# A change to a kernel

A Trainium2 kernel in Tile. Each change is traced through the code before it is run; then its result is given, and at the end why.

## The inputs

From the reference program:

~~~python
D_MODEL = 1024
BATCH = 1
SEQ = 512
DEPTH = 2
N_A = DEPTH // 2
N_B = DEPTH - N_A
CONV_WIDTH = 31
N_HEADS = 8
HEAD_DIM = 64
V_DIM = 2 * HEAD_DIM
QK_WIDTH = 2 * N_HEADS * HEAD_DIM
V_WIDTH = N_HEADS * V_DIM
N_BUCKETS = 32
MAX_DISTANCE = 128
Q_BLOCK = 128
N_EXPERTS = 16
N_GROUPS = 4
EXPERTS_PER_GROUP = N_EXPERTS // N_GROUPS
TOP_K = 2
D_EXPERT = 512
ALPHA = (2.0 * DEPTH) ** 0.25
BETA = (8.0 * DEPTH) ** -0.25
LN_EPS = 1e-5
kernel_name = "yoco_conformer_diffattn_grouped_moe"
_drawn_inputs = setup_inputs
def setup_inputs(seed: int = 0) -> dict:
    key = jax.random.key(seed)
    ks = jax.random.split(key, 32)
    nrm = jax.random.normal
    D, f32 = D_MODEL, jnp.float32
    w_kv_k = nrm(ks[9], (D, QK_WIDTH), f32) * D ** -0.5
    w_kv_v = nrm(ks[10], (D, V_WIDTH), f32) * D ** -0.5 * BETA
    return {
        "x": nrm(ks[0], (BATCH, SEQ, D), f32),
        "a_w_pw1": nrm(ks[1], (N_A, D, 2 * D), f32) * D ** -0.5,
        "a_b_pw1": 0.02 * nrm(ks[2], (N_A, 2 * D), f32),
        "a_w_dw": nrm(ks[3], (N_A, CONV_WIDTH, D), f32) * CONV_WIDTH ** -0.5,
        "a_b_dw": 0.02 * nrm(ks[4], (N_A, D), f32),
        "a_ln_g": 1.0 + 0.02 * nrm(ks[5], (N_A, D), f32),
        "a_ln_b": 0.02 * nrm(ks[6], (N_A, D), f32),
        "a_w_pw2": nrm(ks[7], (N_A, D, D), f32) * D ** -0.5 * BETA,
        "a_b_pw2": 0.02 * nrm(ks[8], (N_A, D), f32),
        "w_kv": jnp.concatenate([w_kv_k, w_kv_v], axis=1),
        "b_w_q": nrm(ks[11], (N_B, D, QK_WIDTH), f32) * D ** -0.5,
        "b_lambda": 0.1 * nrm(ks[12], (N_B, 4, HEAD_DIM), f32),
        "b_subln_g": 1.0 + 0.02 * nrm(ks[13], (N_B, V_DIM), f32),
        "b_w_o": nrm(ks[14], (N_B, V_WIDTH, D), f32) * V_WIDTH ** -0.5 * BETA,
        "rel_bias": 0.5 * nrm(ks[15], (N_BUCKETS, N_HEADS), f32),
        "ln_mix_g": 1.0 + 0.02 * nrm(ks[16], (DEPTH, D), f32),
        "ln_mix_b": 0.02 * nrm(ks[17], (DEPTH, D), f32),
        "ln_ffn_g": 1.0 + 0.02 * nrm(ks[18], (DEPTH, D), f32),
        "ln_ffn_b": 0.02 * nrm(ks[19], (DEPTH, D), f32),
        "router_w": nrm(ks[20], (D, N_EXPERTS), f32) * D ** -0.5,
        "router_bias": 0.01 * nrm(ks[21], (N_EXPERTS,), f32),
        "moe_w_gate": nrm(ks[22], (DEPTH, N_EXPERTS, D, D_EXPERT), f32) * D ** -0.5,
        "moe_w_up": nrm(ks[23], (DEPTH, N_EXPERTS, D, D_EXPERT), f32) * D ** -0.5,
        "moe_w_down": nrm(ks[24], (DEPTH, N_EXPERTS, D_EXPERT, D), f32) * D_EXPERT ** -0.5 * BETA,
    }
def setup_inputs(seed=0):
    import zlib
    import numpy as np
    out = dict(_drawn_inputs(seed))
    spreads = {}
    factors = {'a_b_pw1': 3.638, 'b_subln_g': 4.482}
    for name, (base, spread) in spreads.items():
        noise = np.random.default_rng([zlib.crc32(name.encode()), seed]).standard_normal(out[name].shape)
        drawn = base * np.exp(spread * noise) if base else spread * noise
        out[name] = __import__('jax').numpy.asarray(drawn.astype(out[name].dtype))
    for name, factor in factors.items():
        out[name] = (out[name] * factor).astype(out[name].dtype)
    return out
~~~

## The kernel

This version passes the check below. Parts that the changes do not touch are left out, as marked.

~~~python
import itertools
import math
from contextlib import ExitStack
import numpy as np
import concourse.bass as bass
import concourse.tile as tile
from concourse import mybir
from concourse._compat import with_exitstack
F32 = mybir.dt.float32
F32R = mybir.dt.float32r
F16 = mybir.dt.float16
I32 = mybir.dt.int32
# ... lines 13 to 19 left out
D = 1024
T = 512
NT = T // P
KC = D // P
TAPS = 31
HEADS = 8
E = 16
# ... lines 27 to 47 left out
PRI = dict(x=0, w1=1, diag=1, prod=2, add=3, turn=3, w2=4, bp2=5, gw=5, conv=5, tiny=1, hh=1)
# ... lines 49 to 78 left out
class Plan:
# ... lines 80 to 82 left out
    def add(self, eng, cost, fn, reads=(), writes=(), prio=0):
        i = len(self.todo)
        after = set()
# ... lines 86 to 93 left out
        self.todo.append((eng, cost, fn, after, (prio, i)))
    def run(self):
# ... lines 96 to 98 left out
        for i, t in enumerate(self.todo):
            for j in t[3]:
                users[j].append(i)
        begin = [0.0] * n
        free, ready = {}, [i for i in range(n) if not missing[i]]
        self.log = []
        while ready:
# ... lines 106 to 109 left out
            self.log.append((at, cost, eng, prio))
            if eng != "NONE":
                free[eng] = at + cost
            for j in users[i]:
# ... lines 114 to 117 left out
                if not missing[j]:
                    ready.append(j)
# ... lines 120 to 122 left out
        self.tiles = tiles
# ... lines 124 to 135 left out
        self.buf, self.at = buf, 0
# ... lines 137 to 142 left out
def trunk(ctx: ExitStack, tc, x, a_w_pw1, a_b_pw1, a_w_dw, a_b_dw, a_ln_g, a_ln_b, a_w_pw2, a_b_pw2,
          w_kv, b_w_q, b_lambda, b_subln_g, b_w_o, rel_bias,
          ln_mix_g, ln_mix_b, ln_ffn_g, ln_ffn_b,
          router_w, router_bias, moe_w_gate, moe_w_up, moe_w_down, cst, relhot, out):
# ... lines 147 to 152 left out
    cp = ctx.enter_context(tc.tile_pool(name="cp", bufs=1))
    ring = ctx.enter_context(tc.tile_pool(name="ring", bufs=1, reuse_waits="tile"))
# ... lines 155 to 175 left out
    def load(src, shape, queue=None):
        queue = queue or S
        way = ways[-1]
        way.append(way.pop(0))
# ... lines 180 to 194 left out
    def slots(pool):
        out = []
        for t in ("hi", "lo"):
            near = [ring.tile([P, 1024], F32R, tag=t, name=nm(t), bufs=4) for _ in range(4)]
            far = [pool.tile([P, 2048], F32, tag="c", name=nm(t), bufs=4).bitcast(F32R) for _ in range(2)]
            out.append([near[0:2], near[2:4]] + [[f[:, 0:1024], f[:, 1024:2048]] for f in far])
# ... lines 201 to 209 left out
    def mm3(acc, sh, sl, mh, ml, first, last):
        PE.matmul(acc, sh, mh, start=first, stop=False)
# ... lines 212 to 246 left out
    def layer_norm(r, g_bc, b_bc, eps=EPS, between=None):
# ... lines 248 to 254 left out
        if between:
            between(mv, rs)
# ... lines 257 to 339 left out
    def rows_of(ix, pad, ips):
        V.tensor_scalar(pad, ips, 0.0, 4096.0, op0=ALU.is_equal, op1=ALU.mult)
        V.scalar_tensor_tensor(ix, ips, -1.0, pad, op0=ALU.add, op1=ALU.add)
# ... lines 343 to 364 left out
                    PE.matmul(ips, late["oh1"][:, c], tidp[:, c:c + 1], start=(c == 0), stop=(c == NT - 1))
            plan.add("PE", .2, find, [("oh1", c) for c in range(NT)], [("pc", "ips")], 0)
            R["ix1"] = t4("ix1", [P, 1], I32)
            plan.add("DVE", .2, lambda: rows_of(R["ix1"], t4("pad1", [P, 1]), ips), [("pc", "ips")], ["ix1"])
            for h in range(2):
                ks = slice(4 * h, 4 * h + 4)
                split_tasks(plan, *(Later(lambda i=i, ks=ks: R["xT0"][:, i, ks]) for i in range(2)), banks[h][0], 512,
                            ("xT0", 0, h), ("xT0", 1, h), [banks[h][1], "xT0"])
    def route_gates(R):
        g, m1 = R["o1"], t4("gm1", [P, NT, 1])
        V.tensor_tensor(g, R["aff"], R["msk"], op=ALU.mult)
        V.tensor_reduce(m1, g, axis=AX.X, op=ALU.add)
        V.reciprocal(m1, m1)
        V.tensor_scalar(m1, m1, 1.0 / ALPHA, None, op0=ALU.mult)
        V.tensor_tensor(g, g, m1.to_broadcast([P, NT, E]), op=ALU.mult)
        gp = t4("gp", [P, NT, E, 3], F16)
        V.tensor_copy(gp[:, :, :, 0], g)
        for k in (1, 2):
            V.tensor_tensor(g, g, gp[:, :, :, k - 1], op=ALU.subtract)
            V.tensor_scalar(g, g, 4096.0, None, op0=ALU.mult)
            V.tensor_copy(gp[:, :, :, k], g)
        R["gp"] = gp
        cnt = R["cnt"]
        nb = t4("nb", [P, E])
        nb2 = t4("nb2", [P, E])
        V.tensor_scalar(nb, cnt, float(P), None, op0=ALU.is_gt)
        for k in (2, 3):
            V.tensor_scalar(nb2, cnt, float(k * P), None, op0=ALU.is_gt)
            V.tensor_tensor(nb, nb, nb2, op=ALU.add)
        nx = t4("nx", [P, 1])
        V.tensor_reduce(nx, nb, axis=AX.X, op=ALU.add)
        nxi = t4("nxi", [P, 1], I32)
        V.tensor_copy(nxi, nx)
        R["nb"], R["nxi"] = nb, nxi
    def raw_pool(side=None):
        return tc.tile_pool(name=nm("raw"), bufs=1, reuse_waits="tile", **({"side": side} if side else {}))
    def moe(l, R, xsrc, ydst, more, order, pre, ahead):
        with ExitStack() as st:
            mp = st.enter_context(tc.tile_pool(name=f"moe{l}", bufs=2, reuse_waits="tile"))
            ways.append([*order[2:4], order[-1], *order[4:], *order[:2]])
            st.callback(ways.pop)
            xg_bufs = {}
            def onehot(pcol):
                oh = mp.tile([P, NT, P], F16, tag="oh", name=nm("oh"), bufs=3)
                V.tensor_tensor(oh, iota1[:, None, :].to_broadcast([P, NT, P]),
                                pcol.to_broadcast([P, NT, P]), op=ALU.is_equal)
                return oh
            def slot_rows(ips, n):
                pad = mp.tile([P, 4], F32, tag="pad", name=nm("pad"))
                ix = mp.tile([P, 4], I32, tag="ix", name=nm("ix"), bufs=8)
                rows_of(ix[:, :n], pad[:, :n], ips)
                return ix
            def slot_gates(gps, n):
                sg = mp.tile([P, 4], F32, tag="sgate", name=nm("sgate"), bufs=8)
                t = mp.tile([P, 4], F32, tag="sgt", name=nm("sgt"))
                V.tensor_scalar(t[:, :n], gps[:, :, 2], 2.0 ** -24, None, op0=ALU.mult)
                V.scalar_tensor_tensor(t[:, :n], gps[:, :, 1], 2.0 ** -12, t[:, :n], op0=ALU.mult, op1=ALU.add)
                V.tensor_tensor(sg[:, :n], t[:, :n], gps[:, :, 0], op=ALU.add)
                return sg
            def gather(ixcol, i):
                if i % 3 not in xg_bufs:
                    xg_bufs[i % 3] = mp.tile([P, D], F32, name=f"xg{i}_{l}", bufs=1)
                    G.memset(xg_bufs[i % 3], 0.0)
                xg = xg_bufs[i % 3]
                G.indirect_dma_start(out=xg, out_offset=None, in_=xsrc[:, :],
                                     in_offset=bass.IndirectOffsetOnAxis(ap=ixcol, axis=0),
                                     bounds_check=T - 1, oob_is_err=False)
                return xg
            def transposed(xg):
                xh = mp.tile([P, KC, P], F32R, tag="xgh", name=nm("xgh"))
                xl = mp.tile([P, KC, P], F32R, tag="xgl", name=nm("xgl"))
                transpose_tokens(lambda h, pt: split(xh[:, 4 * h:4 * h + 4], xl[:, 4 * h:4 * h + 4], pt), xg, True)
                return xh, xl
            def halves_in(w, get=piece):
                if isinstance(w, list):
                    return [r if isinstance(r, list) else parts(r) for r in w]
                v = w.rearrange("(p j) f -> p j f", j=KC)
                return [get(v[:, 4 * h:4 * h + 4], [P, 4, F]) for h in range(2)]
            def halves_out(w):
                if isinstance(w, list):
                    return [parts(r.rearrange("p a b -> p (a b)").rearrange("p (j d) -> p j d", j=2)) for r in w]
                v = w.rearrange("(p j) d -> p j d", j=4)
                return [piece(v[:, 2 * h:2 * h + 2], [P, 2, D]) for h in range(2)]
            def project(xh, xl, w):
                acc = bank([P, F])
                for h in range(2):
                    for j in range(4):
                        k = 4 * h + j
                        wh, wl = w[h][j // 2]
                        mm3(acc, xh[:, k], xl[:, k], wh[:, j % 2], wl[:, j % 2], k == 0, k == KC - 1)
                return acc
            def gated(w, xT):
                g = project(*xT, halves_in(w))
                sg = mp.tile([P, F], F32, tag="sg", name=nm("sg"), bufs=1)
                A.activation(sg, g, AF.Silu)
                return sg
            def product(w, xT, sg):
                u = project(*xT, halves_in(w))
                hh = mp.tile([P, F], F32, tag="hh", name=nm("hh"), bufs=1)
                V.tensor_tensor(hh, sg, u, op=ALU.mult)
                return hh
            def expert_out(wd, hh, ixcol, gcol):
                hT = mp.tile([P, 4, P], F32R, tag="hTh", name=nm("hTh"), bufs=1)
                hL = mp.tile([P, 4, P], F32R, tag="hTl", name=nm("hTl"), bufs=1)
                hv = hh.rearrange("t (p j) -> t j p", j=4)
                pt = tbank([P, 4, P])
                for j in range(4):
                    PE.transpose(pt[:, j], hv[:, j], ident)
                split(hT, hL, pt)
                wdp = halves_out(wd)
                y = mp.tile([P, D], F32, tag="y", name=nm("y"), bufs=3)
                accs = [bank([P, 512]) for _ in range(2)]
                for h in range(2):
                    for j in range(2):
                        wh, wl = wdp[h][j]
                        k = 2 * h + j
                        for n in range(2):
                            c = slice(n * 512, (n + 1) * 512)
                            mm3(accs[n], hT[:, k], hL[:, k], wh[:, 0, c], wl[:, 0, c], k == 0, k == 3)
                for n in range(2):
                    gated_sum = A.activation(y[:, n * 512:(n + 1) * 512], accs[n], AF.Copy, scale=gcol).ins
                G.indirect_dma_start(out=ydst[:, :], out_offset=bass.IndirectOffsetOnAxis(ap=ixcol, axis=0),
                                     in_=y, in_offset=None, bounds_check=T - 1, oob_is_err=False,
                                     compute_op=ALU.add)
                return gated_sum
            rows, gate = {}, {}
            def find_rows(es, ohs):
                ips = tbank([P, len(es)])
                for k, e in enumerate(es):
                    ohs[e] = onehot(R["pos"][:, :, e:e + 1])
                    for b in range(NT):
                        PE.matmul(ips[:, k:k + 1], ohs[e][:, b], tidp[:, b:b + 1], start=(b == 0), stop=(b == NT - 1))
                t = slot_rows(ips, len(es))
                for k, e in enumerate(es):
                    rows[e] = t[:, k:k + 1]
            def find_gates(es, ohs):
                gps = tbank([P, len(es), 3])
                for k, e in enumerate(es):
                    for b in range(NT):
                        PE.matmul(gps[:, k], ohs[e][:, b], R["gp"][:, b, e], start=(b == 0), stop=(b == NT - 1))
                t = slot_gates(gps, len(es))
                for k, e in enumerate(es):
                    gate[e] = t[:, k:k + 1]
            xT, ohs = {}, {}
            def extra_block(j):
                def t(name, shape, dt=F32):
                    return mp.tile(shape, dt, tag=name, name=nm(name), bufs=1)
                nb = R["nb"]
                pre3 = t("pre3", [P, E, E])
                V.tensor_tensor(pre3, cs[:, C_T16 - P:C_T16 - P + E * E].rearrange("p (a b) -> p a b", a=E),
                                nb[:, None, :].to_broadcast([P, E, E]), op=ALU.mult)
                pre = t("pre", [P, E])
                V.tensor_reduce(pre, pre3, axis=AX.X, op=ALU.add)
                pin = t("pin", [P, E])
                V.tensor_tensor(pin, pre, nb, op=ALU.add)
                s1 = t("ovs1", [P, E])
                V.tensor_scalar(s1, pre, float(j), None, op0=ALU.is_le)
                hot = t("ovhot", [P, E])
                V.scalar_tensor_tensor(hot, pin, float(j), s1, op0=ALU.is_gt, op1=ALU.mult)
                ev = t("ovev", [P, 1])
                V.tensor_tensor(s1, hot, eidx, op=ALU.mult)
                V.tensor_reduce(ev, s1, axis=AX.X, op=ALU.add)
                ei = t("ovei", [P, 1], I32)
                V.tensor_copy(ei, ev)
                er = nc.values_load(ei[0:1, 0:1], engines=(ET.SP,), min_val=0, max_val=E - 1)
                V.tensor_scalar(s1, pre, -float(P), float(P * (j + 1)), op0=ALU.mult, op1=ALU.add)
                V.tensor_tensor(s1, s1, hot, op=ALU.mult)
                off = t("ovoff", [P, 1])
                V.tensor_reduce(off, s1, axis=AX.X, op=ALU.add)
                hot_b = hot[:, None, :].to_broadcast([P, NT, E])
                w3 = t("ovw3", [P, NT, E])
                pj = t("ovpj", [P, NT, 1])
                V.tensor_tensor(w3, R["pos"], hot_b, op=ALU.mult)
                V.tensor_reduce(pj, w3, axis=AX.X, op=ALU.add)
                V.tensor_scalar(pj, pj, off[:, 0:1], None, op0=ALU.subtract)
                gj = t("ovgj", [P, NT, 3], F16)
                gj32 = t("ovgj32", [P, NT, 3])
                for k in range(3):
                    V.tensor_tensor(w3, R["gp"][:, :, :, k], hot_b, op=ALU.mult)
                    V.tensor_reduce(gj32[:, :, k:k + 1], w3, axis=AX.X, op=ALU.add)
                V.tensor_copy(gj, gj32)
                oh = onehot(pj)
                ips = tbank([P, 1])
                gps = tbank([P, 1, 3])
                for b in range(NT):
                    PE.matmul(ips, oh[:, b], tidp[:, b:b + 1], start=(b == 0), stop=(b == NT - 1))
                for b in range(NT):
                    PE.matmul(gps[:, 0], oh[:, b], gj[:, b], start=(b == 0), stop=(b == NT - 1))
                ix = slot_rows(ips, 1)
                sg = slot_gates(gps, 1)
                xg = gather(ix[:, 0:1], E + j)
                return dict(er=er, ix=ix, sg=sg, xg=xg)
            def weights_of(er):
                return [w[l, bass.ds(er, 1)].rearrange("o a b -> (o a) b") for w in (moe_w_gate, moe_w_up, moe_w_down)]
            def run_extra(j, blk):
                with tc.If(n_ovf > j):
                    if blk is None:
# ... lines 562 to 568 stand in the diff
            def weight(w, e):
                if not pre:
                    return w[l, e]
                return [pre.pop(0), pre.pop(0) if pre else
                        load(w[l, e].rearrange("(p j) f -> p j f", j=KC)[:, 4:8], [P, 4, F])]
            groups = {1: [4, 5, 6, 7], 3: [8, 9, 10, 11], 7: [12, 13, 14, 15]}
            first, sg, sums = None, {}, []
            xT[0], rows[1] = (R["xT0"][:, 0], R["xT0"][:, 1]), R["ix1"]
            ahd = [gather(rows[1], 1)]
            sg[0] = gated(weight(moe_w_gate, 0), xT[0])
            for e in range(E):
                if e in groups:
                    find_rows(groups[e], ohs)
                    find_gates(groups[e], ohs)
                if e == 1:
                    ahd.append(gather(rows[4], 4))
                if e + 1 < E:
                    xT[e + 1] = transposed(ahd.pop(0))
                if e and e + 4 < E:
                    ahd.append(gather(rows[e + 4], e + 4))
                if e == 0:
                    find_rows([0, 2, 3], ohs)
                    ahd += [gather(rows[i], i) for i in (2, 3)]
                hh = product(weight(moe_w_up, e), xT[e], sg[e])
                if e + 1 < E:
                    sg[e + 1] = gated(weight(moe_w_gate, e + 1), xT[e + 1])
                if e == 0:
                    route_gates(R)
                    ohs[1] = onehot(R["pos"][:, :, 1:2])
# ... lines 598 to 603 stand in the diff
            first["w"] = weights_of(first["er"])
            n = 1 if ahead else 2
            for i, get in enumerate(ahead):
                if i:
                    with tc.issue_after(sums[E - 1 - len(ahead) + i]):
                        get(lambda *a: load(*a, A))
                else:
                    with tc.issue_after(nxt["load"]):
                        get(load)
            with tc.issue_after(nxt["load"]):
                if n == 1:
                    ways[-1] = more[:1]
                for i in range(n):
                    first["w"][i] = halves_in(first["w"][i], load)
            ways[-1] = more[2 - n:]
            run_extra(0, first)
            ways.pop()
            return sums[-1]
    def combine(pool, ysrc, tb, g_bc, b_bc):
        r = pool.tile([P, D], F32, tag="cr", name=nm("cr"), bufs=4)
        S.dma_start(r, ysrc[P * tb:P * (tb + 1)])
        layer_norm(r, g_bc, b_bc, EPS / ALPHA ** 2)
        return r
    def out_norm(l, st):
        p = st.enter_context(tc.tile_pool(name=f"on{l}", bufs=1, reuse_waits="tile"))
        return vec_bc(p, ln_ffn_g[l], f"gf{l}"), vec_bc(p, ln_ffn_b[l], f"bf{l}")
    def split_tasks(plan, hi, lo, src, n, hk, lk, sk, low="V", prio=0, lprio=None):
        now = lambda t: t[:] if isinstance(t, Later) else t
        plan.add("ACT", n / 1120 + .03, lambda: A.activation(now(hi), src, AF.Copy), sk, [hk], prio)
        name, eng, cost = dict(V=("DVE", V, n / 930 + .05), G=("POOL", G, n / 435 + .1))[low]
        plan.add(name, cost,
            lambda: eng.tensor_tensor(now(lo), src, now(hi).bitcast(F32), op=ALU.subtract), sk + [hk], [lk],
            prio if lprio is None else lprio)
    def rows_out(plan, l, b, z, zk, acc, turned, logit, rx, norm, last=False):
        add = plan.add
        zs = [slice(512 * n, 512 * (n + 1)) for n in range(2)]
        for n in range(2):
            add("DVE", .6, lambda n=n: V.scalar_tensor_tensor(
                z[:, zs[n]], z[:, zs[n]], ALPHA, acc[n][0], op0=ALU.mult, op1=ALU.add), [acc[n][1]], [(zk, n)])
        for n in range(2):
            pt, pk = turned[n]
            def turn(n=n, pt=pt):
                for j in range(4):
                    PE.transpose(pt[:, j], z[:, P * (4 * n + j):P * (4 * n + j + 1)], ident)
            add("PE", .43, turn, [(zk, n)], [pk], 1)
            add("ACT", .5, lambda n=n, pt=pt: A.activation(norm[rx][:, 4 * n:4 * n + 4], pt, AF.Copy), [pk, "late"],
                [(rx, n)])
        pl, lk = logit
        def logits():
            for j in range(KC):
                PE.matmul(pl, norm[rx][:, j], rterms[l][0][:, j], start=(j == 0), stop=(j == KC - 1))
        add("PE", .9, logits, [(rx, 0), (rx, 1)], [lk], 1)
        nk = ("norm", b)
        def stats():
            st = cp.tile([P, 2, 6], F32, tag="ln_st", name=nm("ln_st"), bufs=4)
            for n in range(2):
                V.bn_stats(st[:, n], z[:, zs[n]])
            norm["mv", b] = cp.tile([P, 2], F32, tag="ln_mv", name=nm("ln_mv"), bufs=4)
            V.bn_aggr(norm["mv", b], st)
            norm["rs", b] = cp.tile([P, 1], F32, tag="ln_rs", name=nm("ln_rs"), bufs=4)
            V.tensor_scalar(norm["rs", b], norm["mv", b][:, 1:2], EPS, None, op0=ALU.add)
        add("DVE", 1.5, stats, [(zk, 0), (zk, 1)], [nk])
        add("POOL", .5, lambda: G.tensor_tensor(norm["rs", b], norm["rs", b], mhalf[:, 0:1], op=ALU.pow), [], [nk])
        add("DVE", .3, lambda: negated_logits(l, lg[:, b], pl, norm["mv", b], norm["rs", b]), [nk, lk], [("lg", b)])
        for n in range(2):
            zv = lambda n=n: z[:, zs[n]]
            if last and n == 0:
                add("DVE", .07, lambda: V.scalar_tensor_tensor(
                    norm["nr"], norm["mv", b][:, 0:1], -1.0, norm["rs", b], op0=ALU.mult, op1=ALU.mult), [nk], ["nr"])
                add("ACT", .6, lambda zv=zv: A.activation(zv(), zv(), AF.Identity, scale=norm["rs", b][:, 0:1],
                                                          bias=norm["nr"][:, 0:1]), ["nr"], [(zk, n)], 1)
                def rest(zv=zv, n=n):
                    G.tensor_tensor(zv(), zv(), norm["g"][:, zs[n]], op=ALU.mult)
                    G.tensor_tensor(zv(), zv(), norm["b"][:, zs[n]], op=ALU.add)
                add("POOL", 2.6, rest, ["ln_g", "ln_b"], [(zk, n)], 1)
                continue
            for k, at, op in (("g", lambda: norm["mv", b], ALU.subtract), ("b", lambda: norm["rs", b], ALU.mult)):
                add("DVE", .66, lambda zv=zv, n=n, k=k, at=at, op=op: V.scalar_tensor_tensor(
                    zv(), zv(), at()[:, 0:1], norm[k][:, zs[n]], op0=op, op1=ALU.mult if k == "g" else ALU.add),
                    [nk, "ln_" + k], [(zk, n)], 1)
        for to, prio in ((xs[l], 0), (ys[l], 2)):
# ... lines 685 to 691 left out
    def first_parts(plan, pieces):
        for i in range(2):
            for u in range(4):
                def part(k, u=u, i=i):
                    if not u and not k:
                        raw_of[i], pieces[i] = pieces[i], []
                    if u % 2 == 0 and not k:
                        pieces[i].append([ring.tile([P, 2, 512], F32R, tag=t, name=nm(t), bufs=4) for t in ("hi", "lo")])
# ... lines 700 to 711 left out
    m0 = m0_stack.enter_context(tc.tile_pool(name="m0", bufs=1, reuse_waits="tile"))
    xh = Halves([more0[2][0].tile([P, 4, T], F32R, tag="d", name=nm("xh"), bufs=2) for _ in range(2)])
    xl = Halves([m0.tile([P, 4, T], F32R, name=nm("xl")) for _ in range(2)])
    xt = [m0.tile([P, D], F32, name=f"xt{b}") for b in range(NT)]
    ma = ma_stack.enter_context(tc.tile_pool(name="m0a", bufs=1, reuse_waits="tile"))
# ... lines 717 to 721 left out
    hh = [ma.tile([P, T + TAPS - 1], F32R, name=nm("hh")) for _ in range(2)]
# ... lines 723 to 732 left out
    sums = cp.tile([P, 4, E], F32, name="gsum")
# ... lines 734 to 786 left out
    for b in rx:
        for hf in range(2):
# ... lines 789 to 797 left out
            split_tasks(plan, xh[:, ks, tsl], xl[:, ks, tsl], pt, 512, ("xh", hf, b), ("xl", hf, b), [("bk", i)])
# ... lines 799 to 823 left out
    def pw1(acc, i, cc, k0):
        s = i % 4
        wh, wl = (t[s][cc].rearrange("p (k c) -> p k c", k=KC) for t in (his, los))
        for k in range(k0, k0 + 4):
            mm3(acc, wh[:, k], wl[:, k], xh[:, k], xl[:, k], k == 0, k == KC - 1)
# ... lines 829 to 850 left out
    for q in range(4):
        for cc in range(2):
            c = 2 * q + cc
            two = []
            for g in range(2):
                i = 2 * q + g
                n = 2 * (c % 2) + g
                for k0 in (0, 4):
                    hf = k0 // 4
                    add("PE", 2.57, lambda n=n, i=i, cc=cc, k0=k0: pw1(bk[n], i, cc, k0),
                        [("hi", i % 4, cc), ("lo", i % 4, cc)] + [(t, hf, b) for t in ("xh", "xl") for b in rx],
                        [("bk", n)], 2)
                two.append(n)
# ... lines 864 to 874 left out
            if c == 0:
# ... lines 876 to 892 left out
                add("DVE", .1, lambda: V.tensor_copy(sums, pw), [("bk", 7)], ["sums"], 9)
                for l in range(2):
                    rterms[l] = gw[:, :, l], sums[:, l], sums[:, 2 + l]
# ... lines 896 to 904 left out
    groups = iter([(his[i][u], los[i][u], ("hi", i, u), ("lo", i, u)) for i in range(2) for u in range(2)]
                  + [tuple(t.tiles[i // 2].rearrange("p k t -> p (k t)")[:, 1024 * (i % 2):1024 * (i % 2 + 1)] for t in (xh, xl))
                     + (("A", i), ("A", 4 + i)) for i in range(4)])
    a_keys = [(t, hf, b) for t in ("xh", "xl") for hf in range(2) for b in rx]
# ... lines 909 to 912 left out
    def conv(c, segs):
# ... lines 914 to 916 left out
        at, w = None, 0
        for si, seg in enumerate(segs):
# ... lines 919 to 921 left out
            if eng == "P":
                i = next(hp)
                split_tasks(plan, hh[i], hl[i], h[:, c], T + 30, ("hh", i), ("hl", i), [("h", c)], HL_LOW, PRI["hh"])
                bank_ = next(pe_bank)
                w0 = w
                for s0 in range(w, w + n, 8):
# ... lines 928 to 937 left out
                    for t0 in range(0, m, 2):
                        def taps(t0=t0, s0=s0, m=m, dh=dh, dl=dl, i=i, bank_=bank_, w0=w0, n=n):
                            for t in range(t0, min(t0 + 2, m)):
                                v = s0 + t
                                mm3(bk[bank_], dh[:, t], dl[:, t], hh[i][:, v:v + T], hl[i][:, v:v + T],
                                    v == w0, v == w0 + n - 1)
                        add("PE", .645 * min(2, m - t0), taps, kk + [("hh", i), ("hl", i)], [("bk", bank_)], prio)
# ... lines 945 to 1030 left out
    ma_keys = [("h", c) for c in range(KC)] + [("wT", 0), ("wT", 1), "wTh", "wTl", "sig"] \
        + [(t, i) for t in ("hh", "hl") for i in range(2)] + [("prod", i) for i in range(3)]
# ... lines 1033 to 1044 left out
    def pw2(b, n, ks):
        tsl = slice(P * b, P * (b + 1))
        for k in ks:
            s = W2_SLOT[2 * (k // 4) + n]
            wh, wl = (row_of(t[s], k) for t in (his, los))
            mm3(bk[2 * (b % 2) + n], xh[:, k, tsl], xl[:, k, tsl], wh, wl, k == 0, k == KC - 1)
# ... lines 1051 to 1054 left out
    for c in range(KC):
# ... lines 1056 to 1059 left out
        split_tasks(plan, xh[:, c], xl[:, c], y[c], 512, ("sh", c), ("sl", c), [("y", c)], LN_LOW[c])
# ... lines 1061 to 1087 left out
    def first_load(i):
# ... lines 1089 to 1091 left out
        w = (moe_w_gate, moe_w_up, moe_w_down)[m][0, e]
# ... lines 1093 to 1097 left out
        first0.append(raw)
# ... lines 1099 to 1117 left out
    for hf in range(2):
        ahead0.append(lambda get, hf=hf: nxt.setdefault("wv", []).append(
            get(w_kv[:, D:D + 512].rearrange("(h j p) c -> h p j c", h=2, p=P)[hf], [P, 4, 512])))
    for name in ("kT", "qT"):
        ahead0.append(lambda get, name=name: nxt.update({name: qk_pieces(qk_w[name], 0, get)}))
# ... lines 1123 to 1134 left out
    xp = xst.enter_context(tc.tile_pool(name="m1x", bufs=1, side="right", reuse_waits="tile"))
    xh = xp.tile([P, KC, T], F32R, name="xh1")
    xl = xp.tile([P, KC, T], F32R, name="xl1")
    cb = cst_.enter_context(tc.tile_pool(name="cmb0", bufs=1, reuse_waits="tile"))
# ... lines 1139 to 1162 left out
    slot = {p: i % 4 for i, p in enumerate(pieces)}
# ... lines 1164 to 1184 left out
    for b in rx:
# ... lines 1186 to 1200 left out
        for n in range(2):
# ... lines 1202 to 1218 left out
            split_tasks(plan, xh[:, ks, tsl], xl[:, ks, tsl], xv, 512, ("xh", n, b), ("xl", n, b),
# ... lines 1220 to 1224 left out
    def x_keys(n, bs=rx):
        return [(t, n, b) for t in ("xh", "xl") for b in bs]
    def change():
# ... lines 1228 to 1230 left out
        more1.append((dp, "d", 2))
        at = ats.enter_context(tc.tile_pool(name="m1a", bufs=1, reuse_waits="tile"))
# ... lines 1233 to 1248 left out
    def value_row(n, b):
        tsl, m = slice(P * b, P * (b + 1)), mm_bank()
        for k in range(0, KC, 2):
            p = ("V", n, k // 4)
            def go(k=k, s=slot[p]):
                for j in (k, k + 1):
                    mm3(bk[m], xh[:, j, tsl], xl[:, j, tsl], row_of(his[s], j), row_of(los[s], j),
# ... lines 1256 to 1258 left out
    def qk_proj(j):
        for i, (name, sc) in enumerate((("K", 1.0), ("Q", 0.125))):
            for m in range(2):
# ... lines 1262 to 1264 left out
                for k in range(0, KC, 2):
                    def go(k=k, acc=acc, wh=wh, wl=wl):
                        for c in (k, k + 1):
                            mm3(bk[acc], wh[:, c], wl[:, c], xh[:, c], xl[:, c], c == 0, c == KC - 1)
# ... lines 1269 to 1335 left out
    def attend(j, rows=tuple(reversed(rx))):
        for i in rows:
# ... lines 1338 to 1423 left out
    def first_load(i):
# ... lines 1425 to 1427 left out
        w = (moe_w_gate, moe_w_up, moe_w_down)[m][1, e]
# ... lines 1429 to 1433 left out
        first1.append(raw)
# ... lines 1435 to 1458 left out
    cb = sb1.enter_context(tc.tile_pool(name="cmb1", bufs=1, reuse_waits="tile"))
    rows = [cb.tile([P, D], F32, name=f"cr{b}") for b in rx]
    for b in rx:
        add("SP", 1.46, lambda b=b: S.dma_start(rows[b], ys[1][P * b:P * (b + 1)]), [], [("r", b, n) for n in range(2)])
    for b in rx:
        r = rows[b]
# ... lines 1465 to 1492 left out
_INS = ["x", "a_w_pw1", "a_b_pw1", "a_w_dw", "a_b_dw", "a_ln_g", "a_ln_b", "a_w_pw2", "a_b_pw2",
        "w_kv", "b_w_q", "b_lambda", "b_subln_g", "b_w_o", "rel_bias",
        "ln_mix_g", "ln_mix_b", "ln_ffn_g", "ln_ffn_b",
        "router_w", "router_bias", "moe_w_gate", "moe_w_up", "moe_w_down"]
def kernel(**inputs):
# ... lines 1498 to 1502 left out
    for name in _INS + ["cst", "relhot"]:
        a = np.ascontiguousarray({"cst": cst, "relhot": relhot}[name] if name in ("cst", "relhot") else inputs[name])
        arrays[f"in_{name}"] = a
        args.append(nc.dram_tensor(f"in_{name}", a.shape, mybir.dt.from_np(a.dtype), kind="ExternalInput").ap())
    args.append(nc.dram_tensor("out", (1, T, D), F32, kind="ExternalOutput").ap())
# ... lines 1508 to 1511 left out
~~~

## The check

Each version is built for the chip and then run in the instruction-level simulator with its race detector on. The run must end, and the outputs must be finite and agree with the reference within bounds. A version can fail by a data race, a semaphore race, a deadlock, NaN or inf, wrong values, a read of memory that it has not written, or a refusal by the build. The simulator fills memory that was never written with NaN and refuses most reads of bytes that still belong to an earlier tile. Tile gives a tile its slot at its first write; tiles of one tag take their slots in the order in which the code first writes them, while other ready work may be reordered; a deadlock over slots is found when the kernel is built. The race detector takes semaphore waits and drains, with what follows from them, as order. Queue order serves between TensorE's matmuls and transposes, except in the row-tile case below; on another engine it does not order a compute instruction's write after an earlier compute instruction's read, whatever the distance. It also counts as data races, when nothing orders them, two engines on one PSUM bank and 32-partition quadrant, reads included; two matmuls from different row tiles of one tiling mode into one bank and quadrant; and two Pool instructions in which different Q7 cores both read or both write the same 16 partitions, the cores being counted from each operand's start partition. A wait on an engine's compute instruction covers its earlier compute instructions. Most reads of SBUF or PSUM bytes last written under another tensor's name are refused, padding included.

## Change 1, to the kernel above

~~~diff
--- before.py
+++ after.py
@@ -562,7 +562,7 @@
                         blk = extra_block(j)
                         blk["w"] = weights_of(blk["er"])
                     wg, wu, wd = blk["w"]
-                    xt_ = transposed(blk["xg"])
+                    xt_ = blk["xT"] if "xT" in blk else transposed(blk["xg"])
                     expert_out(wd, product(wu, xt_, gated(wg, xt_)), blk["ix"][:, 0:1], blk["sg"][:, 0:1])
                     if j + 1 < MAX_EXTRA:
                         run_extra(j + 1, None)
@@ -598,6 +598,8 @@
                     find_gates([0, 1, 2, 3], ohs)
                 if e == E - 3:
                     first = extra_block(0)
+                if e == E - 1:
+                    first["xT"] = transposed(first["xg"])
                 sums.append(expert_out(weight(moe_w_down, e), hh, rows[e], gate[e]))
             n_ovf = nc.values_load(R["nxi"][0:1, 0:1], min_val=0, max_val=MAX_EXTRA)
             ways.append([home])
~~~

### Trace

1. Hunks.
 - `run_extra`: `xt_` comes from `blk["xT"]` when that key exists, otherwise from `transposed(blk["xg"])`. It touches tags `xgh` and `xgl` (pool `mp`, default bufs=2) and the transpose banks.
 - Expert loop: at `e == E - 1`, `first["xT"] = transposed(first["xg"])` is written before the last `expert_out`. Same tags, same buffer `xg_bufs[1]`, no new tag or shape.

2. Is `first` a dict with `xg` by then? `first = extra_block(0)` runs at e=13 and returns `dict(er=er, ix=ix, sg=sg, xg=xg)`. The new line runs at e=15. `first["w"]` is set after the loop, and `run_extra(0, first)` reads both. For j>=1, `blk` is None, so `extra_block(j)` builds a dict without `xT` and the old path is taken. The names hold.

3. Slots of `xgh`/`xgl`, by hand. The loop calls `transposed` at `if e + 1 < E`. At e=0, xT[1] takes slot 0; at e=1, xT[2] takes slot 1; at e=7, xT[8] takes slot 1; at e=13, xT[14] takes slot 1; at e=14, xT[15] takes slot 0. At e=15 that branch is closed, and the new call is the 16th, taking slot 1.
 Could slot 1 still have readers? xT[14] is read by `gated(...)` at e=13 and `product(...)` at e=14, both written earlier. Neither waits on anything made after the new call. xT[15] in slot 0 is read by the gate at e=14 and by `product` at e=15, which stands above the new line. No cycle arises at first write.

4. Gather buffers. `gather(ix[:, 0:1], E + j)` with j=0 gives 16 % 3 = 1. Earlier users of buffer 1 are 1, 4, 7, 10 and 13; block 13 is transposed at e=12, before `extra_block(0)` at e=13. Later gathers into buffer 1 before e=15? The last loop gather is `e + 4 < E` at e=11, block 15, buffer 0. So buffer 1 still holds the extra block's rows at e=15. The read and the gather touch one tile, so Tile gives the DMA semaphore wait. Order of the transposes after the gather is closed by that dependency.

5. What does the now unconditional read see when there is no overflow? `nb` is zero, so `hot` is zero, `off` is zero and `pj` is zero. The start value of `iota1` is in lines not printed, but `rows_of` maps an `ips` of zero to 4095, above `bounds_check=T - 1`, so the gather skips such rows. Buffer 1 was memset once and then filled by expert 13's gather, so its bytes are finite and carry the same tile's name. The transposed result is then unread, since its only reader sits inside `tc.If(n_ovf > j)`. No NaN and no unwritten read.

6. Values when overflow exists: the same `xg` goes through the same `transposed` function. Nothing writes `first["xT"]` between e=15 and the If. `expert_out` at e=15 uses tags `hTh`, `hTl` and `y`, not `xgh`. The result is unchanged.

7. PSUM. The transposes take banks from an allocator whose lines are left out. Inside `transposed`, each `pt` is evacuated by `split`. `expert_out`'s own `tbank` is first written after the new call's banks, so it does not hold a bank the new call needs. The bank accesses on TensorE and the copying engines are ordered by Tile's same-bank tracking. Operands are the same as in every other block: fp32 source from SBUF, output to PSUM, legal for TensorE.

8. Slots across the conditional. `first["xT"]` is first written outside the If and last read inside it. `ix`, `sg` and `xg` of `first` already cross that way. In nested blocks, j=1 takes slot 0 (xT[15], all readers outside and earlier). j=2 takes slot 1, held by `first["xT"]`, whose readers `gated(wg, xt_)` and `product(wu, xt_, ...)` stand earlier in the enclosing body. Can that slot be released inside the If? By program order the accessors precede the request, and a release depends only on accessors. Whether the builder keeps an outer tile until the conditional ends is not shown; `ix` with bufs=8 need not exercise it for small `MAX_EXTRA`. This remains the only open risk, a slot deadlock at build.

9. Neighbours and `issue_after`. `sums[E - 1 - len(ahead) + i]` still indexes the same expert activations, because `sums.append` runs once per expert. The new instructions wait on none of the loads ahead, so those NoSync edges close no cycle. SBUF use is unchanged.

10. Weighing: values, buffers and ordering hold. The riskiest access is the read of `first["xT"]` in the If, covered by slot 1 staying unclaimed until j=2, after its readers. The forecast is a pass, with a build deadlock over that slot as the alternative.

Verdict before the run: it passes the check (chance of passing: 77 in 100).

### Result

The version deadlocked.

~~~text
DeadlockException: Deadlock detected!
Tile xgh_907_5100 (needed by I-5032, BassTileConditionalBlock from kernel.py::560) is waiting for a slot of tag 'xgh' of pool 'moe0' (bufs=2); only 1 of that tag's slots is held (by xgh_824_4775), but this control-flow block can't start until as many are free as its body uses.
If the tiles on a line above must be live at the same time, raise bufs= for their tag or give some of them another tag.
  line 1510, in kernel: with tile.TileContext(nc) as tc:
~~~

## Trying a fix

Step 8 named it: `first["xT"]` holds one of two `xgh` slots across the block from line 560 (I-5032), whose nested blocks need both. Writing later blocks into `first["xT"]` removes their demand, for `xgl` too, without more SBUF.

~~~diff
--- before.py
+++ after.py
@@ -431,7 +431,7 @@
                                      bounds_check=T - 1, oob_is_err=False)
                 return xg
-            def transposed(xg):
-                xh = mp.tile([P, KC, P], F32R, tag="xgh", name=nm("xgh"))
-                xl = mp.tile([P, KC, P], F32R, tag="xgl", name=nm("xgl"))
+            def transposed(xg, to=None):
+                xh, xl = to or (mp.tile([P, KC, P], F32R, tag="xgh", name=nm("xgh")),
+                                mp.tile([P, KC, P], F32R, tag="xgl", name=nm("xgl")))
                 transpose_tokens(lambda h, pt: split(xh[:, 4 * h:4 * h + 4], xl[:, 4 * h:4 * h + 4], pt), xg, True)
                 return xh, xl
@@ -563,5 +563,5 @@
                         blk["w"] = weights_of(blk["er"])
                     wg, wu, wd = blk["w"]
-                    xt_ = blk["xT"] if "xT" in blk else transposed(blk["xg"])
+                    xt_ = blk["xT"] if "xT" in blk else transposed(blk["xg"], first["xT"])
                     expert_out(wd, product(wu, xt_, gated(wg, xt_)), blk["ix"][:, 0:1], blk["sg"][:, 0:1])
                     if j + 1 < MAX_EXTRA:
~~~

The conditional body no longer requests `xgh` or `xgl`, so the outer pair can stay live throughout it. Each nested block overwrites the pair only after the enclosing block's projections have read it, and Tile tracks those accesses. The nested gathers already write outer `xg` tiles in the same way. No slot or byte is added. What remains is an unseen fault in the order of writes across nested conditionals, or one hidden by the deadlock. Chance of passing: 87 in 100.

The patched version passed the check.

The pass confirms that the block can start once its nested bodies request no `xgh` tile. It cures the fault and keeps the early transpose of the first extra block. Given up is the alternation of two slots: each nested transpose into the shared pair must wait for the enclosing block's projections. "nested blocks need both" rests on the message's rule, since `MAX_EXTRA` is not printed. The patched version was not run on a chip, and which nested blocks executed is not shown.

## Why change 1 failed

The message gives the rule: a control-flow block "can't start until as many are free as its body uses". The body counts nested blocks too, whether or not they execute. A tile written before the outer block and read inside it cannot be released until the outer block has been scheduled, so the nested block waits for the slot and the slot waits for the outer block, which holds the nested one.

Before the change, every outside reader of these tiles came before the block, so both slots could be free at its start.

On a chip. The build stops while the instructions are being ordered, so no program exists and nothing reaches a chip.

The trace in hindsight. Step 8 found the right tile but went wrong in handing out slots inside the conditional as in straight code: "j=2 takes slot 1", after readers that "stand earlier in the enclosing body", because "a release depends only on accessors". Those accessors are inside the outer block, which also holds the nested block that needs the slots, and an If is scheduled as a discrete unit. Counting the tag at the nested block's entry would have shown the danger.

Its comparison with `ix`, `sg` and `xg` was weak. `ix` and `sgate` have bufs=8, and `xg` uses the standing tiles of `xg_bufs`, so no nested block requests a new `xg` tile. The patched version gives the `xT` pair that same standing form.

Step 3's count of 16 calls is right, but its "No cycle arises" covered only the new tile's own first write. Step 10 treated the order of readers inside the block as covering the risk, though it did name a build deadlock as the alternative.

To carry over. When a tile is first written before a Tile conditional and still read inside it, count that tag's slots at the entry of each block nested in that conditional: the slots held across the nested block by tiles that it does not use, plus the tiles of the tag that its body, nested blocks included, uses, must fit in `bufs`. With no slot held across it, the body before the change, with at least three `xgh` tiles, was accepted with two slots.
